# Hybrid transformer layer with top-k attention, gated convolution and squared-ReLU feed-forward

A Trainium2 kernel in Tile, and a series of changes to it. Each change is traced through the code, then its result is given.

The kernel splits fp32 operands into high and low F32R parts with `split` and forms most of its products on PE from two or three matmuls that accumulate in PSUM. It projects the inputs, selects keys per query by a bitwise search in `topk`, and runs softmax attention in `att_softmax` and `att_values`, with the masked scores in SBUF tiles `L`. The feed-forward part is a list of `Step` objects with load, prep, mm and post functions. `run` issues them under `tc.manual_schedule`, with loads six steps ahead and prep three ahead. Tile gives out slots by tag and generates the semaphores from the tracked reads and writes, while the listed engines keep the order of the code.

## The inputs

The reference program's inputs, by name, type and shape:

~~~text
x_prompt: float32 [1, 1024, 1024]
x_sample: float32 [1, 32, 1024]
cache_k: float32 [1, 1, 128, 2, 64]
cache_v: float32 [1, 1, 128, 2, 64]
cache_kidx: float32 [1, 1, 128, 64]
state_conv: float32 [1, 1, 2, 512]
w_in: float32 [1, 1024, 2888]
conv_w: float32 [1, 3, 512]
w_o: float32 [1, 1024, 1024]
ln1_g: float32 [1, 1024]
ln1_b: float32 [1, 1024]
w_ff1: float32 [1, 1024, 4096]
w_ff2: float32 [1, 4096, 1024]
ln2_g: float32 [1, 1024]
ln2_b: float32 [1, 1024]
rel_bias: float32 [32, 8]
~~~

## The kernel

This version passes the check below. Parts that the changes do not touch are left out, as marked.

~~~python
import math
from contextlib import ExitStack
import numpy as np
import concourse.bass as bass
import concourse.tile as tile
from concourse import mybir
from concourse._compat import with_exitstack
F32 = mybir.dt.float32
F32R = mybir.dt.float32r
BF16 = mybir.dt.bfloat16
I32 = mybir.dt.int32
AF = mybir.ActivationFunctionType
OP = mybir.AluOpType
PSUM = bass.MemoryType.PSUM
DRAM = bass.MemoryType.DRAM
T, TP, TS, D = 1056, 1024, 32, 1024
KALL = 1184
CHUNKS = [(0, 384), (384, 384), (768, 288)]
H, Q = 528, 264
QUARTERS = [(792, Q), (528, Q), (264, Q), (0, Q)]
CLASSIC = (14, 30, 15, 31)
PAIRS = [(0, 1, 2, 3, 4), (5, 6, 7, 8, 9), (10, 11, 12, 13)]
IDX_CHUNKS = [(256, 384), (640, 416)]
Q_LO = 256
ALPHA = 2.0 ** 0.25
EPS = 1e-5
TB = 3
SB = 6
LB = 6
PB = 3
MMB, QKB, TRB, PVB = 1, 2, 3, 1
WB, RB = 3, 2
WB2, RB2, XR = 6, 3, 4
NEGP = -(2.0 ** 100)
LOWEST = -(2.0 ** 126)
BIG = 2.0 ** 127
KP = 160
PLAN = (
# ... lines 39 to 48 left out
MID = tuple("w00 w01 w02 x20 w03 w04 l10 l11 l12 x10 w05 w06 w07 l00 f00 f10 f01 l01 f11 l02 x00 tt "
            "f20 f30 f21 f31 f02 f12 f22 f32 f03 f13 f23 f33".split())
def native(t, g2, i0):
    return t == 7
E = mybir.EngineType
ORDERED = {E.DVE, E.Activation, E.Pool, E.PE, E.SP}
def f32(ap):
    return ap.bitcast(F32)
@with_exitstack
def hybrid_layer(ctx, tc, xT, win, wkw, wo, w1, w2, ckT, cv, ckiT, scT, cw, lnp, rb, cst, oh,
                 yT, kT_o, vT_o, kiT_o, pc_o, sc_o):
    nc = tc.nc
    V, S, G, PE = nc.vector, nc.scalar, nc.gpsimd, nc.tensor
    consts = ctx.enter_context(tc.tile_pool(name="consts", bufs=1))
    dram = ctx.enter_context(tc.tile_pool(name="dram", bufs=1, space=DRAM))
    big = ctx.enter_context(tc.tile_pool(name="big", bufs=1))
    area = big.tile([128, 8 * T], F32R, name="area")
    small = ctx.enter_context(tc.tile_pool(name="small", bufs=3))
    early = ExitStack()
    wp = early.enter_context(tc.tile_pool(name="wp", side="right", bufs=WB))
    scr = early.enter_context(tc.tile_pool(name="scr", side="right", bufs=1))
    def new_whl():
        return wp.tile([128, 2, 512], F32R, name="whl")
    def new_wraw():
        return wp.tile([128, 512], F32, name="wraw", bufs=RB)
    phase1 = ExitStack()
    ph = phase1.enter_context(tc.tile_pool(name="ph", bufs=1))
    proj_phase = ExitStack()
    pa = proj_phase.enter_context(tc.tile_pool(name="pa", bufs=1))
    psum = proj_phase.enter_context(tc.tile_pool(name="psum", bufs=1, space=PSUM))
    def mm_ps():
        return psum.tile([128, 512], F32, name="mm", bufs=3)
    def qk_ps():
        return psum.tile([128, 512], F32, name="qk", bufs=4)
    def tr_ps():
        return psum.tile([128, 512], F32, name="tr", bufs=1)
    def split(raw, hi, lo, lo_eng=None, hi_eng=None):
        if hi_eng is None:
            S.activation(hi, raw, AF.Copy)
        else:
            hi_eng.tensor_copy(hi, raw)
        (lo_eng or G).tensor_tensor(lo, raw, f32(hi), op=OP.subtract)
    def load_w(src, K, M):
        his, los = [], []
        for k0 in range(0, K, 4):
            hl = new_whl()
            hi, lo = hl[:, 0, :4 * M], hl[:, 1, :4 * M]
            raw = new_wraw()[:, :4 * M]
            nc.sync.dma_start(raw, src[:, k0 * M:(k0 + 4) * M])
            split(raw, hi, lo)
            for k in range(4):
# ... lines 100 to 102 left out
    def dense(ps, wh, wl, xh, xl, cols):
        K = len(xh)
        for k in range(K):
            a, b = xh[k][:, cols], xl[k][:, cols]
            PE.matmul(ps, wh[k], a, start=(k == 0), stop=False)
            PE.matmul(ps, wh[k], b, start=False, stop=False)
            PE.matmul(ps, wl[k], a, start=False, stop=(k == K - 1))
    def part(o, i, n):
        return area[:, o + i * n:o + i * n + n]
    def tmp(shape, name, dt=F32, bufs=TB):
        n = int(np.prod(shape[1:]))
        t = pa.tile([128, 1200], dt, name=name, tag="t", bufs=bufs)
# ... lines 115 to 118 left out
    def stg(shape, name, dt=F32):
        n = int(np.prod(shape[1:]))
        t = pa.tile([128, 384], dt, name=name, tag="g", bufs=SB)
# ... lines 122 to 125 left out
    def slot(shape, name, dt=F32R):
        n = int(np.prod(shape[1:]))
        t = pa.tile([128, T], dt, name=name, tag="s", bufs=8)
# ... lines 129 to 134 left out
    xt = [big.tile([128, 2, T], F32R, name=f"xh{i}", tag=f"big{i}") for i in range(4)]
# ... lines 136 to 139 left out
    def load_x(k, m, c0, n):
        raw = slot([128, m, n], "xraw", F32)
        nc.sync.dma_start(raw, xsrc[:, k:k + m, c0:c0 + n])
        split(raw, xt[k // 2][:, k % 2:k % 2 + m, c0:c0 + n], xl2[:, k:k + m, c0:c0 + n], lo_eng=V)
# ... lines 144 to 148 left out
    cs = consts.tile([128, 384], F32, name="cs")
    nc.sync.dma_start(cs, cst)
    ident, anti, ones = cs[:, 0:128], cs[:, 128:256], cs[:, 256:384]
    lnw = consts.tile([128, 4, 8], F32, name="lnw")
    nc.scalar.dma_start(lnw, lnp)
    cwt = consts.tile([128, 4, 3], F32, name="cwt")
    nc.scalar.dma_start(cwt, cw)
    eps = consts.tile([128, 1], F32, name="eps")
    V.memset(eps, EPS)
    antir = consts.tile([128, 128], F32R, name="antir")
    S.activation(antir, anti, AF.Copy)
    for c0, n in CHUNKS[1:]:
        for k in range(0, 8, 2):
            load_x(k, 2, c0, n)
    def proj(src, M, chunks, evac, w=None):
        wh, wl = w or load_w(src, 8, M)
        for c0, n in chunks:
# ... lines 166 to 168 left out
    def key_col(c0, n):
        if c0 + n > TP:
            m = TP - c0
            return [(0, m, KP + c0), (m, n - m, 128)]
        return [(0, n, KP + c0)]
    ckr = small.tile([64, 128], F32, name="ckr", bufs=1)
    nc.scalar.dma_start(ckr, ckiT)
    wi = consts.tile([128, 9, 8], F32, name="wi")
    def evac_kw(ps, c0, n):
# ... lines 178 to 180 left out
        for t in range(max(2, c0 // 128), (c0 + n + 127) // 128):
            R = 128 if t < 8 else 32
# ... lines 183 to 196 left out
    def stack_evac(ps, n, even, odd):
        S.activation(even[0:64], ps[0:64, :n], AF.Copy, scale=0.125)
        S.activation(odd[64:128], ps[64:128, :n], AF.Copy, scale=0.125)
        V.scalar_tensor_tensor(even[64:128], ps[0:64, :n], 0.125, f32(even[0:64]), op0=OP.mult, op1=OP.subtract)
        V.scalar_tensor_tensor(odd[0:64], ps[64:128, :n], 0.125, f32(odd[64:128]), op0=OP.mult, op1=OP.subtract)
# ... lines 202 to 204 left out
            def evac_qi(ps, c0, n, j=j):
                o = slice(c0 - Q_LO, c0 - Q_LO + n)
                stack_evac(ps, n, qi[2 * j][:, o], qi[2 * j + 1][:, o])
            proj(win[j], 128, [chunk], evac_qi)
    def key_chunks(N):
        c = (N + 511) // 512
        return [(i * (N // c), N // c) for i in range(c)]
    score = {}
    def scores(t):
        R, N, k0 = (128, (t + 1) * 128, KP) if t < 8 else (32, 160, 0)
        s = ph.tile([128, N], F32, name=f"s{t}")
# ... lines 216 to 235 left out
    rbt = small.tile([32, 8], F32, name="rbt", bufs=1)
# ... lines 237 to 241 left out
    far = small.tile([8, 1], F32, name="far", bufs=1)
# ... lines 243 to 245 left out
    vd = dram.tile([8, 384], F32, name="vd")
    nc.sync.dma_start(vd, vb)
    kh = [ph.tile([128, KALL], F32R, name=f"kh{g}") for g in range(2)]
    kl = [ph.tile([128, KALL], F32R, name=f"kl{g}") for g in range(2)]
# ... lines 250 to 266 left out
    vv = ph.tile([128, 10, 256], F32R, name="vv")
    def v_split(src, i, R):
        v3 = src.rearrange("p (g d) -> p g d", g=2)
        hi = vv[:R, i].rearrange("p (g d) -> p g d", g=4)[:, 0:4:3, :]
        S.activation(hi, v3, AF.Copy)
        V.tensor_tensor(vv[:R, i, 64:192].rearrange("p (g d) -> p g d", g=2), v3, f32(hi), op=OP.subtract)
    def evac_v(ps, c0, n):
# ... lines 274 to 276 left out
        for o in range(0, n, 128):
            R = min(128, n - o)
# ... lines 279 to 287 left out
    for i in range(4):
        gc = {}
        def evac_gc(ps, c0, n, gc=gc):
            gc[c0] = stg([128, n], "gc")
            S.activation(gc[c0], ps[:, :n], AF.Copy)
# ... lines 293 to 296 left out
        def evac_h(ps, c0, n, gc=gc, u=u):
            m = min(n, TP - c0)
            V.tensor_tensor(u[:, 2 + c0:2 + c0 + m], ps[:, :m], gc[c0][:, :m], op=OP.mult)
            if m < n:
                V.tensor_tensor(u[:, TP + 4:T + 4], ps[:, m:n], gc[c0][:, m:n], op=OP.mult)
# ... lines 302 to 307 left out
        def evac_gb(ps, c0, n, u=u, i=i, ch=ch, cl=cl):
            y = stg([128, n], "y")
            m = min(n, TP - c0)
            for o, w, uc in ([(0, m, c0)] if m == n else [(0, m, c0), (m, n - m, TP + 2)]):
                yo = y[:, o:o + w]
                S.activation(yo, u[:, uc:uc + w], AF.Copy, scale=cwt[:, i, 0:1])
                for tap in (1, 2):
                    to = stg([128, n], "tap")[:, o:o + w]
                    S.activation(to, u[:, uc + tap:uc + tap + w], AF.Copy, scale=cwt[:, i, tap:tap + 1])
                    G.tensor_tensor(yo, yo, to, op=OP.add)
            V.tensor_tensor(y, ps[:, :n], y, op=OP.mult)
            split(y, ch[:, c0:c0 + n], cl[:, c0:c0 + n])
        proj(win[8 + 3 * i], 128, CHUNKS, evac_gb)
    qd = dram.tile([8, 128, T], F32R, name="qd")
    for j in range(4):
        def evac_q(ps, c0, n, j=j):
            qe, qo = stg([128, n], "qe", F32R), stg([128, n], "qo", F32R)
            stack_evac(ps, n, qe, qo)
            nc.sync.dma_start(f32(qd[2 * j, :, c0:c0 + n]), f32(qe))
            nc.sync.dma_start(f32(qd[2 * j + 1, :, c0:c0 + n]), f32(qo))
        proj(win[18 + j], 128, CHUNKS, evac_q)
    conv0_h, conv0_l = [part(0, i, 384) for i in range(4)], [part(1536, i, 384) for i in range(4)]
# ... lines 330 to 332 left out
    z = [big.tile([128, 2, T], F32, name=f"z{i}", tag=f"big{i}") for i in range(4)]
    def w_o_conv(d, w, ch, cl, cols, chunk, xr):
        c0, n = chunk
        ps = mm_ps()
        dense(ps[:, :n], *w, ch, cl, cols)
        nc.scalar.dma_start(xr, xT[d * 128:d * 128 + 128, c0:c0 + n])
        V.scalar_tensor_tensor(z[d // 2][:, d % 2, c0:c0 + n], xr, ALPHA, ps[:, :n], op0=OP.mult, op1=OP.add)
    for d in range(8):
        w = load_w(wo[d][:, 0:512], 4, 128)
        for c0, n in CHUNKS[1:]:
            w_o_conv(d, w, conv_h, conv_l, slice(c0, c0 + n), (c0, n), stg([128, n], "xr"))
    def topk(ts, on_act):
        nb = len(ts)
        cand = small.tile([128, nb], I32, name="cand")
        cnt = small.tile([128, nb], F32, name="cnt")
        v = small.tile([128, nb], I32, name="v")
        dims = [(score[t], score[t].shape[0], score[t].shape[1], 256 if t < 8 else 40) for t in ts]
        V.memset(cnt, 0.0)
        def junk(R, N):
            return scr.tile([128, 768], F32, name="junka" if on_act else "junk").bitcast(BF16)[:R, :N]
        def scratch(R, n, name):
            return scr.tile([128, 768], F32, name=name)[:R, :n]
        for b in range(31, -1, -1):
            for i, (s, R, N, k) in enumerate(dims):
                c = 0.0 if b == 31 else f32(cand[:R, i:i + 1])
                if on_act:
                    S.activation(junk(R, N), s, AF.Sign, bias=c, scale=-1.0, accum_out=cnt[:R, i:i + 1])
                else:
                    V.tensor_scalar(junk(R, N), s, c, -float(k), op0=OP.is_ge, op1=OP.add, accum_out=cnt[:R, i:i + 1])
            w = -1.0 if b == 31 else float(1 << b)
            for i in (range(nb) if on_act else [slice(None)]):
                vi, ci, ni = (a[:, i:i + 1] if on_act else a for a in (v, cand, cnt))
                if on_act:
                    V.tensor_scalar(vi, ni, float(dims[i][2] - 2 * dims[i][3]), w, op0=OP.is_gt, op1=OP.mult)
                else:
                    V.tensor_scalar(vi, ni, 0.0, w, op0=OP.is_lt, op1=OP.mult)
                if b == 31:
                    V.tensor_scalar(ci, vi, 0x40000000, None, op0=OP.bitwise_xor)
                elif b and on_act:
                    V.tensor_scalar(ci, ci, vi, 1 << (b - 1), op0=OP.bitwise_xor, op1=OP.bitwise_xor)
                elif b:
                    V.scalar_tensor_tensor(ci, vi, 1 << (b - 1), ci, op0=OP.bitwise_xor, op1=OP.bitwise_xor)
                else:
                    V.tensor_tensor(ci, vi, ci, op=OP.bitwise_xor)
        if on_act:
            up = small.tile([128, 2, nb], F32, name="up", bufs=1)
            for i, (s, R, N, k) in enumerate(dims):
                th = f32(cand[:R, i:i + 1])
                V.tensor_scalar(junk(R, N), s, th, -float(k), op0=OP.is_gt, op1=OP.add, accum_out=cnt[:R, i:i + 1])
# ... lines 382 to 388 left out
            x = small.tile([128, nb], I32, name="x", bufs=1)
# ... lines 390 to 392 left out
        for i, (s, R, N, k) in enumerate(dims):
            th = f32(cand[:R, i:i + 1])
            V.tensor_scalar(junk(R, N), s, th, -float(k), op0=OP.is_gt, op1=OP.add, accum_out=cnt[:R, i:i + 1])
            lim = small.tile([128, 1], F32, name="lim", bufs=1)
            V.tensor_scalar(lim[:R], cnt[:R, i:i + 1], -NEGP, None, op0=OP.mult)
            prev = 0.0
            for c, n in key_chunks(N):
# ... lines 400 to 403 left out
                if c + n < N:
                    carry = small.tile([128, 1], F32, name="carry", bufs=1)
# ... lines 406 to 413 left out
    pb = phase1.enter_context(tc.tile_pool(name="pb", reuse_waits="tile", bufs=1))
    psums = ExitStack()
    psum_m = psums.enter_context(tc.tile_pool(name="psum_m", reuse_waits="tile", bufs=MMB, space=PSUM))
    psum_b = phase1.enter_context(tc.tile_pool(name="psum_b", reuse_waits="tile", bufs=1, space=PSUM))
    def mm_ps():
        return psum_m.tile([128, 512], F32, name="mm_b")
    def st_ps():
        return psum_m.tile([128, 512], F32, name="st_b", bufs=1)
    def qk_ps():
        return psum_b.tile([128, 512], F32, name="qk_b", bufs=QKB)
    def tr_ps():
        return psum_b.tile([128, 512], F32, name="tr_b", bufs=TRB)
    qs_, ao_, done = {}, {}, {}
    def load_q(t, g):
        R = 128 if t < 8 else 32
        qs_[t, g] = pb.tile([128, 4, R], F32R, name="q", bufs=3)
        G.dma_start(qs_[t, g], qd[4 * g:4 * g + 4, :, t * 128:t * 128 + R].rearrange("h p t -> p h t"))
    def pv_ps():
        return psum_b.tile([128, 512], F32, name="pv_b", bufs=PVB)
    hh, hl = [], []
    for g in range(2):
        hh.append(pb.tile([128, 4, 256], F32R, name=f"hh{g}"))
        hl.append(pb.tile([128, 4, 256], F32R, name=f"hl{g}"))
        hr = pb.tile([128, 4, 256], F32, name="hr", tag="pt", bufs=PB)
# ... lines 438 to 442 left out
    edge = consts.tile([128, 256], F32, name="edge")
# ... lines 444 to 446 left out
    def at_part(chunk, lo):
        c0, n = chunk
        o = at_o[c0] + 4 * n * lo
        return area[:, o:o + 4 * n].rearrange("p (k t) -> p k t", k=4)
    def att_softmax(t, g2):
# ... lines 452 to 454 left out
        q = qs_[t, g2 // 2]
        mask = edge[:R, 256 - N:256] if t < 2 else score[t]
        pad = 128 if t == 0 else 0
        g, h0 = g2 // 2, 2 * (g2 % 2)
        chunks = key_chunks(N)
        mn = small.tile([128, 2, 2], F32, name="mn")
        ls = []
        for i in range(2):
            L = pb.tile([128, 1024], F32, name="L", tag="L", bufs=LB)[:R, :N]
            ls.append(L)
            qh = q[:, h0 + i, :]
            for ci, (c, n) in enumerate(chunks):
                ps = qk_ps()
                last = ci == len(chunks) - 1
                w = max(n, 256)
                kc = slice(k0 + c - pad, k0 + c - pad + w)
                PE.matmul(ps[:R, :w], qh, kh[g][:, kc], start=True, stop=False)
                mm = PE.matmul(ps[:R, :w], qh, kl[g][:, kc], start=False, stop=not last)
                if last:
                    PE.matmul(ps[:R, w - 256:w], antir[:, :R], hh[g][:, h0 + i, :], start=False, stop=False)
                    mm = PE.matmul(ps[:R, w - 256:w], antir[:, :R], hl[g][:, h0 + i, :], start=False, stop=True)
                done["QK"] = mm
                V.tensor_tensor_reduce(L[:, c:c + n], ps[:R, pad:pad + n], mask[:, c:c + n], -1.0, -LOWEST,
                                       op0=OP.add, op1=OP.min, accum_out=mn[:R, i, ci:ci + 1])
        sm = small.tile([128, 2], F32, name="sm")
        for h in range(2):
            if len(chunks) == 2:
                V.tensor_scalar(mn[:R, h, 0:1], mn[:R, h, 0:1], mn[:R, h, 1:2], None, op0=OP.min)
            S.activation(ls[h], ls[h], AF.Exp, bias=mn[:R, h, 0:1], scale=-1.0, accum_out=sm[:R, h:h + 1])
        rs = small.tile([128, 2], F32, name="rs")
        V.reciprocal(rs[:R], sm[:R])
        V.tensor_scalar(ls[0], ls[0], rs[:R, 0:1], None, op0=OP.mult)
        S.activation(ls[1], ls[1], AF.Copy, scale=rs[:R, 1:2])
        return ls
    def att_values(t, g2, ls):
        R = 128 if t < 8 else 32
        kts = list(range(t + 1)) if t < 8 else [8, 9]
        g, q0 = g2 // 2, t * 128
        if g2 == 0:
            ao_[t] = pb.tile([128, 4, 128], F32, name="ao")
        ao = ao_[t]
        pv = pv_ps()
        for i0 in range(0, len(kts), 2):
            pair = kts[i0:i0 + 2]
            ps = tr_ps()
            for i, kt in enumerate(pair):
                K = 128 if kt < 9 else 32
                for h in range(2):
                    o = (2 * i + h) * R
                    PE.transpose(ps[:K, o:o + R], ls[h][:, (i0 + i) * 128:(i0 + i) * 128 + K], ident[:R, :R])
            pt = pb.tile([128, 2, 512], F32R, name="pt", tag="pt", bufs=PB)
            for i, K, w in ([(0, 128, 2 * R * len(pair))] if t < 8 else [(0, 128, 2 * R), (1, 32, 2 * R)]):
                o = slice(2 * R * i, 2 * R * i + w)
                if native(t, g2, i0):
                    S.activation(f32(pt[:K, 0, o]), ps[:K, o], AF.Copy)
                    continue
                S.activation(pt[:K, 0, o], ps[:K, o], AF.Copy)
                V.tensor_tensor(pt[:K, 1, o], ps[:K, o], f32(pt[:K, 0, o]), op=OP.subtract)
            for i, kt in enumerate(pair):
                K = 128 if kt < 9 else 32
                o = slice(2 * R * i, 2 * R * i + 2 * R)
                vs = vv[:K, kt, 128 * g:128 * g + 128]
                if native(t, g2, i0):
                    PE.matmul(pv[:, :2 * R], f32(vs), f32(pt[:K, 0, o]), start=(kt == kts[0]), stop=(kt == kts[-1]))
                    continue
                PE.matmul(pv[:, :2 * R], vs, pt[:K, 0, o], start=(kt == kts[0]), stop=False)
                PE.matmul(pv[:, :2 * R], vs, pt[:K, 1, o], start=False, stop=(kt == kts[-1]))
        a, b = slice(64 * g, 64 * g + 64), slice(64 - 64 * g, 128 - 64 * g)
        j = 2 * (g2 % 2)
        o = ao[a, j:j + 2, :R]
        S.activation(o, pv[b, :2 * R].rearrange("p (h q) -> p h q", h=2), AF.Copy)
        V.tensor_tensor(o, pv[a, :2 * R].rearrange("p (h q) -> p h q", h=2), o, op=OP.add)
        if g2 > 1:
            ch = CHUNKS[min(t // 3, 2)]
            k, c = slice(j, j + 2), slice(q0 - ch[0], q0 - ch[0] + R)
            split(ao[:, k, :R], at_part(ch, 0)[:, k, c], at_part(ch, 1)[:, k, c], lo_eng=V if t == 0 else G)
    def w_o_attn(d, c0, n, w=None):
        wh, wl = w or load_w(wo[d][:, 512:1024], 4, 128)
        ps = mm_ps()
        hi, lo = at_part((c0, n), 0), at_part((c0, n), 1)
        dense(ps[:, :n], wh, wl, [hi[:, k] for k in range(4)], [lo[:, k] for k in range(4)], slice(0, n))
        zs = z[d // 2][:, d % 2, c0:c0 + n]
        V.tensor_tensor(zs, ps[:, :n], zs, op=OP.add)
    def wide(name, n):
        return scr.tile([128, 768], F32, name=name).rearrange("p (a b) -> p a b", a=2)[:, :, :n]
    def ln_mean(c0, n, add_eng):
        cols = slice(c0, c0 + n)
        s1 = wide("junk", n)
        for i in range(1, 4):
            add_eng.tensor_tensor(s1, z[0][:, :, cols] if i == 1 else s1, z[i][:, :, cols], op=OP.add)
        mean = st_ps()
        for a in range(2):
            PE.matmul(mean[:, :n], ones, s1[:, a], start=(a == 0), stop=(a == 1))
        return mean
    def ln_var(c0, n, add_eng, mean):
        cols = slice(c0, c0 + n)
        s2 = wide("junka", n)
        for i in range(4):
            zi = z[i][:, :, cols]
            V.tensor_tensor(zi, zi, mean[:, None, :n].to_broadcast([128, 2, n]), op=OP.subtract)
            if i == 0:
                S.activation(s2, zi, AF.Square)
            else:
                sq = wide("tie" if i % 2 else "rank", n)
                S.activation(sq, zi, AF.Square)
                add_eng.tensor_tensor(s2, s2, sq, op=OP.add)
        var = st_ps()
        for a in range(2):
            PE.matmul(var[:, :n], ones, s2[:, a], start=(a == 0), stop=(a == 1))
        return var
    def ln_scale(c0, n, which, var):
        rstd = scr.tile([128, 384], F32, name="rstd")
        S.activation(rstd[:, :n], var[:, :n], AF.Sqrt, bias=eps)
        V.reciprocal(rstd[:, :n], rstd[:, :n])
        for j in range(8):
            zj = z[j // 2][:, j % 2, c0:c0 + n]
            V.scalar_tensor_tensor(zj, zj, lnw[:, 2 * which, j:j + 1], rstd[:, :n], op0=OP.mult, op1=OP.mult)
    def ln(c0, n, which, add_eng):
        mean = ln_mean(c0, n, add_eng)
        ln_scale(c0, n, which, ln_var(c0, n, add_eng, mean))
    def conv_job(d):
        w = load_w(wo[d][:, 0:512], 4, 128)
        w_o_conv(d, w, conv0_h, conv0_l, slice(0, 384), CHUNKS[0],
                 scr.tile([128, 768], F32, name="tie")[:, :384])
    st = {}
    def job(name):
        if name == "tt":
# ... lines 582 to 585 left out
        elif kind == "w":
            w_o_attn(d, *CHUNKS[c], w=w_first[d] if c == 0 and d < 3 else None)
        elif kind == "t":
            topk((d,), True)
# ... lines 590 to 612 left out
    wp2 = ctx.enter_context(tc.tile_pool(name="wp2", reuse_waits="tile", bufs=1))
    ff = ctx.enter_context(tc.tile_pool(name="ff", reuse_waits="tile", bufs=1))
    psum2 = psums.enter_context(tc.tile_pool(name="psum2", reuse_waits="tile", bufs=6, space=PSUM))
    class Ring:
        def __init__(self, *parts, n):
            self.parts = [t[:, o + i * n:o + i * n + n] for t, o, m in parts for i in range(m)]
            self.at = -1
        def next(self):
            self.at += 1
            return self.parts[self.at % len(self.parts)]
    whl_ring = Ring((wp2.tile([128, WB2 * 1024], F32R, name="whl2"), 0, WB2), n=1024)
    wraw_ring = Ring((wp2.tile([128, RB2 * 512], F32, name="wraw2"), 0, RB2), n=512)
    xraw_t = wp2.tile([128, XR * H], F32, name="xraw2")
    xraw, r_ring = Ring((xraw_t, 0, XR), n=H), Ring((xraw_t, 0, 2 * XR), n=Q)
    B = 8 * H
    def part_tile(tag, dt, name):
        return (right[0] if tag == "t3" else ff).tile([128, B], dt, name=name, tag=tag)
    def new_whl():
        return whl_ring.next().rearrange("p (a b) -> p a b", a=2)
    def new_wraw():
        return wraw_ring.next()
    def mm_ps():
        return psum2.tile([128, 512], F32, name="mm2")
    def form_part(t, o=0):
        return t[:, o:o + B].rearrange("p (a k t) -> p a k t", a=2, k=4)
    bt = {n: part_tile(n, F32R, f"b{n}") for n in ("11", "21", "22", "12")}
    xf = {n: form_part(t) for n, t in bt.items()}
    zd = dram.tile([8, 128, T], F32, name="zd")
    hd = dram.tile([14, 7, 128, H], F32, name="hd")
    he = dram.tile([4, 128, T], F32, name="he")
    def x1_part(k, c0, n):
        b = xf[f"{1 + k // 4}{1 + c0 // H}"]
        o = c0 % H
        return b[:, 0, k % 4, o:o + n], b[:, 1, k % 4, o:o + n]
# ... lines 647 to 669 left out
    def combine_x1():
        early.close()
        rp = ctx.enter_context(tc.tile_pool(name="rp", side="right", reuse_waits="tile", bufs=1))
        right.append(rp)
        right.append(rp.tile([128, 4096], F32, name="at"))
# ... lines 675 to 678 left out
        def split_sum(name, i, raw, eng):
            hi = xf[name][:, 0, 2 * i:2 * i + 2]
            S.activation(hi, raw, AF.Copy)
            eng.tensor_tensor(xf[name][:, 1, 2 * i:2 * i + 2], raw, f32(hi), op=OP.subtract)
# ... lines 683 to 697 left out
    acc_pool = ctx.enter_context(tc.tile_pool(name="acc", reuse_waits="tile", bufs=4, space=PSUM))
    def new_acc():
        return acc_pool.tile([128, 2, 512], F32, name="acc")[:, :, :Q]
    def halves(ap):
        return ap.rearrange("p (c t) -> p c t", c=2)
    def split_w(raw):
        hl = new_whl()
        split(raw, hl[:, 0], hl[:, 1])
        return hl
    def add_w(a, b, op):
        s = new_wraw()[:, :512]
        V.tensor_tensor(s, a, b, op=op)
        return s
    def three(ps, wh, wl, xhi, xlo, start, stop, more=False):
        PE.matmul(ps, wh, xhi, start=start, stop=False, skip_group_check=more)
        PE.matmul(ps, wh, xlo, start=False, stop=False, skip_group_check=more)
        PE.matmul(ps, wl, xhi, start=False, stop=stop, skip_group_check=more)
    class Step:
        def __init__(self, load=(), prep=(), mm=(), post=()):
            self.load, self.prep, self.mm, self.post = [list(a) for a in (load, prep, mm, post)]
    rings = [big.tile([128, 4, H], F32, name=f"ring{i}", tag=f"big{i}") for i in range(4)]
    at = right[1]
    aw = {n: Ring((at, 1024 * i, 2), n=512) for i, n in enumerate(("11", "21", "22", "12"))}
    def ff1_steps(p):
# ... lines 722 to 724 left out
        def load(name):
            def f():
                j, o = (16 * (name[0] == "2") + p, 512 * (name[1] == "2"))
                A[name] = aw[name].next()
                nc.sync.dma_start(A[name], w1[j][:, o:o + 512])
            return f
        def step(loads, form, to, xn, post):
            hl = []
            first = to.islower()
# ... lines 734 to 743 left out
        def s1():
            S_[1] = add_w(A["21"], A["22"], OP.add)
            return S_[1]
        def s2():
            S_[2] = add_w(s1(), A["11"], OP.subtract)
            return S_[2]
        def e1(a):
            S.activation(halves(X), a, AF.Copy)
        def e6(b):
            V.tensor_tensor(halves(X), b, halves(X), op=OP.add)
        def e5(c):
            V.tensor_tensor(halves(Y), c, halves(X), op=OP.add)
        def e7(d):
            V.tensor_tensor(halves(Y), d, halves(Y), op=OP.add)
            V.scalar_tensor_tensor(Y, Y, 0.0, Y, op0=OP.max, op1=OP.mult)
            nc.sync.dma_start(hd[p, 2], Y)
        def e2(a):
            S.activation(halves(W), a, AF.Relu)
            V.tensor_tensor(halves(W), a, halves(W), op=OP.mult)
            nc.sync.dma_start(hd[p, 0], W)
# ... lines 764 to 790 left out
    FORM = {"11": 0, "21": 1, "22": 2, "t1": 3, "t2": 4, "t3": 5, "t4": 6}
# ... lines 792 to 815 left out
    def load_z(i):
        def f():
            z.append(big.tile([128, 2, T], F32, name=f"zz{i}", tag=f"big{i}"))
            nc.sync.dma_start(z[i], zd[2 * i:2 * i + 2].rearrange("j p t -> p j t"))
        return f
    def z_half(d, half):
        return z[d // 2][:, d % 2, half * H:half * H + H]
    def hidden_raw():
        return xraw.next()
    def keep(accs, ci, first):
        for d in range(4):
            if ci == 0 and first:
                S.activation(halves(rings2["u"].parts[d]), accs[d], AF.Copy)
            else:
                V.tensor_tensor(halves(rings2["u"].parts[d]), accs[d], halves(rings2["u"].parts[d]), op=OP.add)
    def add_z(m, half, scaled=False):
        def f(accs):
            for d in range(4):
                zs = halves(z_half(4 * m + d, half))
                if scaled:
                    V.scalar_tensor_tensor(zs, zs, ALPHA, accs[d], op0=OP.mult, op1=OP.add)
                else:
                    V.tensor_tensor(zs, accs[d], zs, op=OP.add)
        return f
    def fold(d, m, half, eng):
        def f():
            zs = z_half(4 * m + d, half)
            eng.tensor_tensor(zs, zs, rings2["u"].parts[d], op=OP.add)
        return f
    def ff2_chunk(ci, pairs):
        A, n1, n2, accs = {}, {}, {}, {}
        def load_a(name, p):
            def f():
                t = ring2(name).next()
                nc.sync.dma_start(t, w2[16 * (name[1] == "2") + p, :, 512 * (name[0] == "2"):][:, :512])
                A[name, p] = t
            return f
        def form_s2(p):
# ... lines 854 to 856 left out
            return n2[p]
        def product(loads, form, to, xn, post):
            first = to.islower()
            to = to.lower()
# ... lines 861 to 863 left out
                def load_x(p=p, got=got):
                    got["x"] = hidden_raw()
                    nc.sync.dma_start(got["x"], hd[p, FORM[xn]])
# ... lines 867 to 883 left out
            return out
        def by_features(form, xn, place, post, groups, lo_eng):
            got = {p: {} for p in pairs}
            def load(p):
                def f():
                    got[p]["raw"] = hidden_raw()
                    nc.sync.dma_start(got[p]["raw"], hd[p, FORM[xn]])
                return f
            def make(p):
                def f():
                    got[p]["form"] = form(p)
                return f
            def prep(*ps):
                def f():
                    for p in ps:
                        if "form" not in got[p]:
                            make(p)()
                    for p in ps:
                        w, x = place(pairs.index(p))
                        split(got[p]["raw"], *x, lo_eng=lo_eng(pairs.index(p)))
                        split(got[p]["form"], *w)
                        got[p]["w"], got[p]["x"] = w, x
# ... lines 906 to 918 left out
        def new_pair():
            hl = new_whl()
            return hl[:, 0], hl[:, 1]
        def new_x():
            hl = xhl.next().rearrange("p (a b) -> p a b", a=2)
            return hl[:, 0], hl[:, 1]
        late = []
        def place5(i):
            return new_pair(), new_x()
# ... lines 928 to 933 left out
        def post5(d, acc, cs):
            for m in (1, 0):
                zs = halves(z_half(4 * m + d, 1))
                V.tensor_tensor(zs, acc, zs, op=OP.add)
        def post3(d, acc, cs):
            for c in cs:
                zs = z_half(d, 1)[:, c * Q:c * Q + Q]
                V.tensor_tensor(zs, acc[:, c], zs, op=OP.add)
# ... lines 942 to 954 left out
        return P1, P2, P6, P7, P4, P5, P3
    def run(steps, ahead, ahead_load):
        n, prepared = len(steps), 0
        for i in range(-ahead_load, n):
            if i + ahead_load < n:
                for f in steps[i + ahead_load].load:
                    f()
            while prepared < min(n, i + ahead + 1):
                for f in steps[prepared].prep:
                    f()
                prepared += 1
            if i >= 0:
                for f in steps[i].mm + steps[i].post:
                    f()
# ... lines 969 to 971 left out
        def load():
            got.append(ring2("ln").parts[e])
            nc.sync.dma_start(got[0], he[e, :, half * H:half * H + H])
        def prep():
            hi, lo = (area[:, i * H:i * H + H] for i in (4 * e + 2 * half, 4 * e + 2 * half + 1))
            split(got[0], hi, lo, lo_eng=V)
            eh[e, half] = hi, lo
# ... lines 979 to 982 left out
        def load():
            got.append(ring2("ln").parts[e][:, :512])
            nc.sync.dma_start(got[0], w2[CLASSIC[e], :, m * 512:m * 512 + 512])
# ... lines 986 to 992 left out
    def classic(d, half, c, ps):
        cols = slice(c * Q, c * Q + Q)
        o = d % 4 * 128
        for e in range(4):
            wh, wl = ew[e, d // 4]
            xhi, xlo = eh[e, half]
            three(ps, wh[:, o:o + 128], wl[:, o:o + 128], xhi[:, cols], xlo[:, cols], e == 0, e == 3)
    def unit(tag):
        return ring2("ln").parts[("s1", "s2", "sqa", "sqb", "rstd").index(tag)].rearrange("p (a b) -> p a b", a=2)
    def small_sum(pairs):
        ps = new_acc()[:, 0]
        for i, (a, b) in enumerate(pairs):
            PE.matmul(ps, a, b, start=(i == 0), stop=(i == len(pairs) - 1))
        return ps
    def scaled(c0, n, rstd, parts, eng):
        for i in parts:
            zi = z[i][:, :, c0:c0 + n]
            eng.tensor_tensor(zi, zi, rstd[:, None].to_broadcast([128, 2, n]), op=OP.mult)
    def out(c0, n, parts):
        for j in [2 * i + a for i in parts for a in range(2)]:
            zj = z[j // 2][:, j % 2, c0:c0 + n]
            S.activation(zj, zj, AF.Identity, scale=lnw[:, 2, j:j + 1], bias=lnw[:, 3, j:j + 1])
            nc.sync.dma_start(yT[j * 128:j * 128 + 128, c0:c0 + n], zj)
    def ln2_parts(c0, n, eng):
        cols = slice(c0, c0 + n)
        got = {}
        def total(i):
            def f():
                got["s1"] = unit("s1")
                G.tensor_tensor(got["s1"], z[0][:, :, cols] if i == 1 else got["s1"], z[i][:, :, cols], op=OP.add)
            return f
        def centre():
            mean = small_sum([(ones, got["s1"][:, a]) for a in range(2)])
            got["s2"] = unit("s2")
            for i in range(4):
                zi = z[i][:, :, cols]
                V.tensor_tensor(zi, zi, mean[:, None].to_broadcast([128, 2, n]), op=OP.subtract)
                if i == 0:
                    S.activation(got["s2"], zi, AF.Square)
                else:
                    sq = unit("sqa" if i % 2 else "sqb")
                    S.activation(sq, zi, AF.Square)
                    G.tensor_tensor(got["s2"], got["s2"], sq, op=OP.add)
        def root():
            var = small_sum([(ones, got["s2"][:, a]) for a in range(2)])
            got["rstd"] = unit("rstd")[:, 0]
            S.activation(got["rstd"], var, AF.Sqrt, bias=eps)
            V.reciprocal(got["rstd"], got["rstd"])
        return [total(1), total(2), total(3), centre, root, lambda: scaled(c0, n, got["rstd"], range(2), eng),
                lambda: scaled(c0, n, got["rstd"], range(2, 4), eng)] + [lambda i=i: out(c0, n, (i,)) for i in range(4)]
    def plain_step(q, d):
        got = []
        def mm():
            got.append(new_acc()[:, 0])
            classic(d, q // 2, q % 2, got[0])
        def post():
            zs = z_half(d, q // 2)[:, q % 2 * Q:q % 2 * Q + Q]
            V.tensor_tensor(zs, got[0], zs, op=OP.add)
        return Step(mm=[mm], post=[post])
    def plain(q):
        return [plain_step(q, d) for d in range(8)]
    def last_quarter():
        c0, n = H + Q, Q
        cols = slice(c0, c0 + n)
        got = {}
        steps = plain(3)
        def ztile(d):
            return z[d // 2][:, d % 2, cols]
        def centre(d, e):
            e.tensor_tensor(ztile(d), ztile(d), got["off"], op=OP.add)
        def square(d):
            sq = got["sq"] = unit("sqa" if d % 2 else "sqb")[:, 0]
            sums = got["sums"]
            S.activation(sums[:, 1] if d == 0 else sq, ztile(d), AF.Square)
            if 0 < d < 7:
                V.tensor_tensor(sums[:, 0], ztile(0) if d == 1 else sums[:, 0], ztile(d), op=OP.add)
                V.tensor_tensor(sums[:, 1], sums[:, 1], sq, op=OP.add)
        def offset():
            mid = small_sum([(ones, z[0][:, a, cols]) for a in range(2)])
            got["off"] = n2_ring.parts[0][:, :Q]
            S.activation(got["off"], mid, AF.Copy, scale=-4.0)
            for i in range(4, 8):
                centre(i, G)
        def begin(*ds):
            if ds[0] == 0:
                got["sums"] = unit("s1")
            for i in ds:
                centre(i, V)
                square(i)
        def end():
            sums = got["sums"]
            mean = small_sum([(ones, sums[:, 0]), (ones, ztile(7))])
            var = small_sum([(ones, sums[:, 1]), (ones, got["sq"])])
            mean2 = unit("s2")[:, 0]
            S.activation(mean2, mean, AF.Square)
            pair = unit("rstd")
            mean1, rstd = pair[:, 0], pair[:, 1]
            S.activation(mean1, mean, AF.Copy)
            for i in range(4):
                zi = z[i][:, :, cols]
                e, m = (V, mean) if i < 2 else (G, mean1)
                e.tensor_tensor(zi, zi, m[:, None].to_broadcast([128, 2, n]), op=OP.subtract)
                if i == 0:
                    V.tensor_tensor(mean2, var, mean2, op=OP.subtract)
                    S.activation(rstd, mean2, AF.Sqrt, bias=eps)
                if i == 1:
                    V.reciprocal(rstd, rstd)
            for i, e in ((0, V), (3, G), (1, V), (2, V)):
                scaled(c0, n, rstd, (i,), e)
                out(c0, n, (i,))
        steps[1].post.append(offset)
        steps[2].post.append(lambda: begin(0, 1))
        steps[3].post.append(lambda: begin(2, 3))
        for d in range(4, 8):
            steps[d].post.append(lambda d=d: square(d))
        steps[7].post.append(end)
        return steps
    steps = [st for p in range(14) for st in ff1_steps(p)]
    n = len(steps)
    for ci, pairs in enumerate(PAIRS):
        P1, P2, P6, P7, P4, P5, P3 = ff2_chunk(ci, pairs)
        if ci < len(PAIRS) - 1:
            steps += P1 + P2 + P7 + P4 + P6 + P5 + P3
        else:
            steps += P1 + P2 + P6 + P7 + P4
    for i in range(4):
        steps[n + (-1, 0, 8, 9)[i]].load.append(load_z(i))
    for j in range(8):
        load, prep = classic_x(j % 4, j // 4)
        steps[n + 36 + 4 * j].load.append(load)
        steps[n + 36 + 4 * j].prep.append(prep)
    for j in range(4):
        d = (j + 3) % 4
        P4[j].post[:0] = [fold(d, 1, 0, V), fold(d, 1, 1, G)]
    qs = [plain(0), plain(1), plain(2), last_quarter()]
    P4[0].post.append(fold(3, 0, 1, V))
    for d in range(3):
        P4[1 + d].post.insert(0, fold(d, 0, 1, V))
    (load5, _, prep5, step5), (load3, make3, prep3, step3) = P5, P3
    M5 = [step5(d, (0, 1)) for d in range(4)]
    M3 = [[step3(d, (c,)) for d in range(4)] for c in range(2)]
    steps += qs[0] + qs[1] + M5 + M3[0] + qs[2] + M3[1] + qs[3]
    for j in range(4):
        if j < 3:
            qs[0][4 + j].post.append(make3[j])
        for m, st in enumerate((P4[j], qs[0][j])):
            load, prep = classic_w(j, m)
            st.load.append(load)
            st.prep.append(prep)
        qs[0][5 + j // 2].load.append(load5[j])
        qs[1][3 + j].prep.append(prep5[j])
        M5[1 + j // 2].load.append(load3[j])
    for f, st in zip(prep3, (M5[3], M3[0][0], M3[0][1])):
        st.prep.append(f)
    for q, eng, when in ((0, G, (qs[1][2], qs[1][7], M5[3], M3[0][0], M3[0][0], M3[0][1], M3[0][2], M3[0][3])),
                         (1, V, (M3[0][1], qs[2][5], M3[1][0], M3[1][2], M3[1][1], M3[1][2], M3[1][3], qs[3][0])),
                         (2, G, (M3[1][1], qs[3][3], qs[3][4], qs[3][5], qs[3][5], qs[3][6], qs[3][6], qs[3][7]))):
        when = (qs[q][3], qs[q][5], qs[q][7]) + when
        for f, st in zip(ln2_parts(q * Q, Q, eng), when):
            st.post.append(f)
    with tc.manual_schedule(engines=ORDERED):
        run(steps, 3, 6)
def _consts():
    cst = np.zeros((128, 384), np.float32)
    cst[:, 0:128] = np.eye(128)
    cst[:, 128:256] = np.eye(128)[::-1]
    cst[:, 256:384] = 1.0 / D
    rel = np.arange(384) - 255
    n = np.abs(rel)
    large = 8 + sum((n >= e).astype(np.int64) for e in (12, 16, 23, 32, 46, 64, 91))
    bucket = np.where(rel > 0, 16, 0) + np.where(n < 8, n, large)
    oh = (np.arange(32)[:, None] == bucket[None, :]).astype(np.float32)
    return cst, oh
def _tiles(w, cols):
    k = w.shape[0] // 128
    return w[:, cols].reshape(k, 128, -1).transpose(1, 0, 2).reshape(128, -1)
def _layout(i):
    w = i["w_in"][0]
# ... lines 1171 to 1198 left out
_OUTS = [(D, T), (128, T), (128, T), (64, T), (128, 4, 2), (128, 4, 2)]
def kernel(**inputs):
# ... lines 1201 to 1204 left out
    for name, a in _layout({k: np.asarray(v) for k, v in inputs.items()}).items():
        a = np.ascontiguousarray(a)
        arrays[f"in_{name}_dram"] = a
        args.append(nc.dram_tensor(f"in_{name}_dram", a.shape, mybir.dt.from_np(a.dtype), kind="ExternalInput").ap())
    for i, shape in enumerate(_OUTS):
        args.append(nc.dram_tensor(f"out_{i}_dram", shape, F32, kind="ExternalOutput").ap())
# ... lines 1211 to 1214 left out
    def rows(a):
        return np.ascontiguousarray(a.T)
    def conv(a):
        return np.ascontiguousarray(a.transpose(2, 1, 0).reshape(1, 1, 2, 512))
# ... lines 1219 to 1223 left out
~~~

## The check

Each version is built for the chip and then run in the instruction-level simulator with its race detector on. The run must end, and the outputs must be finite and agree with the reference within bounds. A version can fail by a data race (a PSUM bank conflict among them), a semaphore race, a deadlock, NaN or inf, wrong values, a read of memory that it has not written, or a refusal by the build. The simulator fills memory that was never written with NaN and refuses most reads of bytes that still belong to an earlier tile. Tile gives a tile its slot at its first write; tiles of one tag take their slots in the order in which the code first writes them, while other ready work may be reordered; a deadlock over slots is found when the kernel is built.

## Change 1, to the kernel above

~~~diff
--- before.py
+++ after.py
@@ -474,16 +474,16 @@
                     PE.matmul(ps[:R, w - 256:w], antir[:, :R], hh[g][:, h0 + i, :], start=False, stop=False)
                     mm = PE.matmul(ps[:R, w - 256:w], antir[:, :R], hl[g][:, h0 + i, :], start=False, stop=True)
                 done["QK"] = mm
-                V.tensor_tensor_reduce(L[:, c:c + n], ps[:R, pad:pad + n], mask[:, c:c + n], -1.0, -LOWEST,
-                                       op0=OP.add, op1=OP.min, accum_out=mn[:R, i, ci:ci + 1])
+                V.tensor_tensor_reduce(L[:, c:c + n], ps[:R, pad:pad + n], mask[:, c:c + n], -1.0,
+                                       mn[:R, i, 0:1] if ci else -LOWEST, op0=OP.add, op1=OP.min,
+                                       accum_out=mn[:R, i, ci:ci + 1])
         sm = small.tile([128, 2], F32, name="sm")
         for h in range(2):
-            if len(chunks) == 2:
-                V.tensor_scalar(mn[:R, h, 0:1], mn[:R, h, 0:1], mn[:R, h, 1:2], None, op0=OP.min)
-            S.activation(ls[h], ls[h], AF.Exp, bias=mn[:R, h, 0:1], scale=-1.0, accum_out=sm[:R, h:h + 1])
+            S.activation(ls[h], ls[h], AF.Exp, bias=mn[:R, h, len(chunks) - 1:len(chunks)], scale=-1.0,
+                         accum_out=sm[:R, h:h + 1])
         rs = small.tile([128, 2], F32, name="rs")
         V.reciprocal(rs[:R], sm[:R])
-        V.tensor_scalar(ls[0], ls[0], rs[:R, 0:1], None, op0=OP.mult)
+        G.tensor_scalar(ls[0], ls[0], rs[:R, 0:1], None, op0=OP.mult)
         S.activation(ls[1], ls[1], AF.Copy, scale=rs[:R, 1:2])
         return ls
     def att_values(t, g2, ls):
@@ -546,18 +546,16 @@
         for a in range(2):
             PE.matmul(mean[:, :n], ones, s1[:, a], start=(a == 0), stop=(a == 1))
         return mean
+    def centred(c0, n, i, mean):
+        zi = z[i][:, :, c0:c0 + n]
+        V.tensor_tensor(zi, zi, mean[:, None, :n].to_broadcast([128, 2, n]), op=OP.subtract)
+        sq = wide(("junka", "tie", "rank", "tie")[i], n)
+        S.activation(sq, zi, AF.Square)
+        return sq
     def ln_var(c0, n, add_eng, mean):
-        cols = slice(c0, c0 + n)
-        s2 = wide("junka", n)
-        for i in range(4):
-            zi = z[i][:, :, cols]
-            V.tensor_tensor(zi, zi, mean[:, None, :n].to_broadcast([128, 2, n]), op=OP.subtract)
-            if i == 0:
-                S.activation(s2, zi, AF.Square)
-            else:
-                sq = wide("tie" if i % 2 else "rank", n)
-                S.activation(sq, zi, AF.Square)
-                add_eng.tensor_tensor(s2, s2, sq, op=OP.add)
+        s2 = centred(c0, n, 0, mean)
+        for i in range(1, 4):
+            add_eng.tensor_tensor(s2, s2, centred(c0, n, i, mean), op=OP.add)
         var = st_ps()
         for a in range(2):
             PE.matmul(var[:, :n], ones, s2[:, a], start=(a == 0), stop=(a == 1))
~~~

The change seeds the second chunk's minimum in `att_softmax` from the first, takes the `AF.Exp` bias from the last chunk's column, scales `ls[0]` on `G`, and moves `ln_var`'s centring and squaring into `centred`. Two things are to be checked: whether `mn[:R, i, len(chunks) - 1]` holds the minimum over all chunks, and whether each `wide` buffer in `centred` keeps its squares until `add_eng` has read them.

`key_chunks(N)` makes `(N + 511) // 512` chunks, and `L` is 1024 columns wide, so there are one or two; `mn` of shape `[128, 2, 2]` has a column for each. At `ci` = 0 the reduce starts from `-LOWEST` and writes column 0. At `ci` = 1 it starts from `mn[:R, i, 0:1]` and writes column 1, and Tile tracks that read after write on `V`. Column 1 is then the minimum of both chunks, and with one chunk `len(chunks) - 1` is 0, so the bias column covers all keys. `G.tensor_scalar` touches only `ls[0]` and `rs`, which lie in SBUF.

`scr` has `bufs=1`, and `centred` takes "junka", "tie", "rank", "tie". Only "tie" repeats. The loop issues the add for `i` = 1 before it calls `centred` for `i` = 3, so the second tile's `S.activation` waits for a release that depends on that add. The add needs only `s2` and the first "tie", both already issued, so the wait ends with the squares read. `s2` keeps "junka" through the `var` matmuls.

Verdict: it passes the check.

Result: the version passed the check.

## Change 2, to the kernel above

This one passes the check and is taken as given; some later changes start from it.

~~~diff
--- before.py
+++ after.py
@@ -1061,12 +1061,21 @@
         def centre(d, e):
             e.tensor_tensor(ztile(d), ztile(d), got["off"], op=OP.add)
         def square(d):
-            sq = got["sq"] = unit("sqa" if d % 2 else "sqb")[:, 0]
+            if d > 3:
+                got[d] = unit("sqa" if d % 2 else "sqb")[:, d // 2 % 2]
+                S.activation(got[d], ztile(d), AF.Square)
+                return
+            sq = unit("sqa" if d % 2 else "sqb")[:, 0]
             sums = got["sums"]
             S.activation(sums[:, 1] if d == 0 else sq, ztile(d), AF.Square)
-            if 0 < d < 7:
+            if d:
                 V.tensor_tensor(sums[:, 0], ztile(0) if d == 1 else sums[:, 0], ztile(d), op=OP.add)
                 V.tensor_tensor(sums[:, 1], sums[:, 1], sq, op=OP.add)
+        def total(d):
+            if d == 3:
+                got["stats"] = new_acc()
+            for i, a in enumerate((got["sums"][:, 0], got["sums"][:, 1]) if d == 3 else (ztile(d), got[d])):
+                PE.matmul(got["stats"][:, i], ones, a, start=(d == 3), stop=(d == 7))
         def offset():
             mid = small_sum([(ones, z[0][:, a, cols]) for a in range(2)])
             got["off"] = n2_ring.parts[0][:, :Q]
@@ -1080,9 +1089,7 @@
                 centre(i, V)
                 square(i)
         def end():
-            sums = got["sums"]
-            mean = small_sum([(ones, sums[:, 0]), (ones, ztile(7))])
-            var = small_sum([(ones, sums[:, 1]), (ones, got["sq"])])
+            mean, var = got["stats"][:, 0], got["stats"][:, 1]
             mean2 = unit("s2")[:, 0]
             S.activation(mean2, mean, AF.Square)
             pair = unit("rstd")
@@ -1097,14 +1104,24 @@
                     S.activation(rstd, mean2, AF.Sqrt, bias=eps)
                 if i == 1:
                     V.reciprocal(rstd, rstd)
-            for i, e in ((0, V), (3, G), (1, V), (2, V)):
-                scaled(c0, n, rstd, (i,), e)
-                out(c0, n, (i,))
+            for i in range(4):
+                scaled(c0, n, rstd, (i,), V)
+                zi = z[i][:, :, cols]
+                for a in range(2):
+                    j = 2 * i + a
+                    g, b = lnw[:, 2, j:j + 1], lnw[:, 3, j:j + 1]
+                    if i < 3:
+                        S.activation(zi[:, a], zi[:, a], AF.Identity, scale=g, bias=b)
+                    else:
+                        V.tensor_scalar(zi[:, a], zi[:, a], g, b, op0=OP.mult, op1=OP.add)
+                nc.sync.dma_start(yT[i * 256:i * 256 + 256, c0:c0 + n].rearrange("(a p) t -> p a t", a=2), zi)
         steps[1].post.append(offset)
         steps[2].post.append(lambda: begin(0, 1))
         steps[3].post.append(lambda: begin(2, 3))
         for d in range(4, 8):
             steps[d].post.append(lambda d=d: square(d))
+        for d in range(3, 8):
+            steps[min(d + 1 + (d == 3), 7)].post.append(lambda d=d: total(d))
         steps[7].post.append(end)
         return steps
     steps = [st for p in range(14) for st in ff1_steps(p)]
@@ -1123,11 +1140,12 @@
         steps[n + 36 + 4 * j].prep.append(prep)
     for j in range(4):
         d = (j + 3) % 4
-        P4[j].post[:0] = [fold(d, 1, 0, V), fold(d, 1, 1, G)]
+        P4[j].post[:0] = [fold(d, 1, 0, V)]
     qs = [plain(0), plain(1), plain(2), last_quarter()]
-    P4[0].post.append(fold(3, 0, 1, V))
+    P4[0].post += [fold(3, m, 1, V) for m in range(2)]
     for d in range(3):
-        P4[1 + d].post.insert(0, fold(d, 0, 1, V))
+        for m in range(2):
+            qs[0][2 * d + m].post.append(fold(d, m, 1, V))
     (load5, _, prep5, step5), (load3, make3, prep3, step3) = P5, P3
     M5 = [step5(d, (0, 1)) for d in range(4)]
     M3 = [[step3(d, (c,)) for d in range(4)] for c in range(2)]
~~~

## Change 3, on top of change 2

~~~diff
--- before.py
+++ after.py
@@ -1051,6 +1051,7 @@
         return Step(mm=[mm], post=[post])
     def plain(q):
         return [plain_step(q, d) for d in range(8)]
+    last_out = []
     def last_quarter():
         c0, n = H + Q, Q
         cols = slice(c0, c0 + n)
@@ -1104,6 +1105,8 @@
                     S.activation(rstd, mean2, AF.Sqrt, bias=eps)
                 if i == 1:
                     V.reciprocal(rstd, rstd)
+            for f in last_out:
+                f()
             for i in range(4):
                 scaled(c0, n, rstd, (i,), V)
                 zi = z[i][:, :, cols]
@@ -1114,7 +1117,7 @@
                         S.activation(zi[:, a], zi[:, a], AF.Identity, scale=g, bias=b)
                     else:
                         V.tensor_scalar(zi[:, a], zi[:, a], g, b, op0=OP.mult, op1=OP.add)
-                nc.sync.dma_start(yT[i * 256:i * 256 + 256, c0:c0 + n].rearrange("(a p) t -> p a t", a=2), zi)
+                    (nc.scalar if i == 2 else nc.sync).dma_start(yT[j * 128:j * 128 + 128, c0:c0 + n], zi[:, a])
         steps[1].post.append(offset)
         steps[2].post.append(lambda: begin(0, 1))
         steps[3].post.append(lambda: begin(2, 3))
~~~

The change replaces each two-block output DMA of `last_quarter` with one per block, issues those of `i == 2` from `nc.scalar`, and adds a loop over a new list `last_out`. Two things are to be checked: whether each DMA waits for the final write of `zi[:, a]` on its engine under `manual_schedule`, and whether row block `j` of `yT` matches `zi[:, a]`.

Inside the loop over `a`, the code issues the last write of `zi[:, a]` and then its DMA: `S.activation` for `i` < 3, `V.tensor_scalar` for `i` = 3. Tile records a read after write on those bytes and makes the issuing queue wait for that write's completion. For `i == 2` the DMA sits on the Activation queue behind its own `S.activation`. The queue order alone would not cover it, but the tracked dependency does. Every data wait points to an instruction earlier in the code, so with the fixed orders on SP and Activation these waits cannot close a circle. `last_out` is empty here, so its loop issues nothing.

The replaced DMA mapped `zi[p, a]` to row `i * 256 + a * 128 + p`. With `j = 2 * i + a` the new row is `j * 128 + p`, the same number. `j` runs over 0 to 7, so eight blocks of 128 cover rows 0 to 1023. `c0` = 792 and `n` = 264 end at 1056, which is `T`.

Verdict: it passes the check.

Result: the version passed the check.

## Change 4, on top of change 3

~~~diff
--- before.py
+++ after.py
@@ -1167,10 +1167,13 @@
         st.prep.append(f)
     for q, eng, when in ((0, G, (qs[1][2], qs[1][7], M5[3], M3[0][0], M3[0][0], M3[0][1], M3[0][2], M3[0][3])),
                          (1, V, (M3[0][1], qs[2][5], M3[1][0], M3[1][2], M3[1][1], M3[1][2], M3[1][3], qs[3][0])),
-                         (2, G, (M3[1][1], qs[3][3], qs[3][4], qs[3][5], qs[3][5], qs[3][6], qs[3][6], qs[3][7]))):
+                         (2, G, (M3[1][1], qs[3][2], qs[3][2], qs[3][3], qs[3][4], qs[3][5], None, None))):
         when = (qs[q][3], qs[q][5], qs[q][7]) + when
         for f, st in zip(ln2_parts(q * Q, Q, eng), when):
-            st.post.append(f)
+            if st is None:
+                last_out.append(f)
+            else:
+                st.post.append(f)
     with tc.manual_schedule(engines=ORDERED):
         run(steps, 3, 6)
 def _consts():
~~~

The change issues the third quarter's `root`, `scaled` and first two `out` parts at earlier `qs[3]` steps and moves its last two `out` parts into `end` through `last_out`. Two things are to be checked: whether `unit("s2")` and `unit("rstd")` keep that quarter's values until `root` and both `scaled` calls have read them, and whether the deferred parts write their `yT` rows from fully scaled `z`.

`centre` fills `unit("s2")` at `M3[1][1]`, and `root` now reads it at `qs[3][2]`. In between, the second quarter only scales and writes out, with its last read of `unit("rstd")` at `M3[1][2]`. `begin(0, 1)` stands before `root` in the post list of `qs[3][2]`, but it takes "s1", "sqa" and "sqb". `root` writes `unit("rstd")`; the two `scaled` calls read it at `qs[3][2]` and `qs[3][3]`. `end`, at `qs[3][7]`, is the next to take "s2" and "rstd", and Tile orders its writes after those reads. Both values live long enough.

`ln2_parts` returns 11 functions, and `when` has 3 + 8 entries. The two `None` entries meet `out` for `i` = 2 and 3, and `last_out` is filled before `run` starts. `end` calls both after `scaled` for `range(2, 4)` ran at `qs[3][3]`, and Tile makes each `S.activation` wait for that `G` write. They write rows 512 to 1023; `qs[3][4]` and `qs[3][5]` cover rows 0 to 511, from fully scaled `z`.

Verdict: it passes the check.

Result: the version passed the check.

## Change 5, on top of change 2

~~~diff
--- before.py
+++ after.py
@@ -1051,6 +1051,7 @@
         return Step(mm=[mm], post=[post])
     def plain(q):
         return [plain_step(q, d) for d in range(8)]
+    last_out = []
     def last_quarter():
         c0, n = H + Q, Q
         cols = slice(c0, c0 + n)
@@ -1104,17 +1105,9 @@
                     S.activation(rstd, mean2, AF.Sqrt, bias=eps)
                 if i == 1:
                     V.reciprocal(rstd, rstd)
-            for i in range(4):
-                scaled(c0, n, rstd, (i,), V)
-                zi = z[i][:, :, cols]
-                for a in range(2):
-                    j = 2 * i + a
-                    g, b = lnw[:, 2, j:j + 1], lnw[:, 3, j:j + 1]
-                    if i < 3:
-                        S.activation(zi[:, a], zi[:, a], AF.Identity, scale=g, bias=b)
-                    else:
-                        V.tensor_scalar(zi[:, a], zi[:, a], g, b, op0=OP.mult, op1=OP.add)
-                nc.sync.dma_start(yT[i * 256:i * 256 + 256, c0:c0 + n].rearrange("(a p) t -> p a t", a=2), zi)
+            for i, e in ((0, V), (3, G), (1, V), (2, V)):
+                scaled(c0, n, rstd, (i,), e)
+                out(c0, n, (i,))
         steps[1].post.append(offset)
         steps[2].post.append(lambda: begin(0, 1))
         steps[3].post.append(lambda: begin(2, 3))
@@ -1164,10 +1157,13 @@
         st.prep.append(f)
     for q, eng, when in ((0, G, (qs[1][2], qs[1][7], M5[3], M3[0][0], M3[0][0], M3[0][1], M3[0][2], M3[0][3])),
                          (1, V, (M3[0][1], qs[2][5], M3[1][0], M3[1][2], M3[1][1], M3[1][2], M3[1][3], qs[3][0])),
-                         (2, G, (M3[1][1], qs[3][3], qs[3][4], qs[3][5], qs[3][5], qs[3][6], qs[3][6], qs[3][7]))):
+                         (2, G, (M3[1][1], qs[3][2], qs[3][2], qs[3][3], qs[3][4], qs[3][5], None, None))):
         when = (qs[q][3], qs[q][5], qs[q][7]) + when
         for f, st in zip(ln2_parts(q * Q, Q, eng), when):
-            st.post.append(f)
+            if st is None:
+                last_out.append(f)
+            else:
+                st.post.append(f)
     with tc.manual_schedule(engines=ORDERED):
         run(steps, 3, 6)
 def _consts():
~~~

The change restores the `scaled` and `out` loop in `end`, issues the third quarter's later layer-norm parts at earlier `qs[3]` steps, and appends its last two `out` parts to a new list `last_out`. Two things are to be checked: whether every row of `yT` in that quarter's columns is written, and whether `unit("rstd")` keeps that quarter's values until both its `scaled` calls have read them.

`ln2_parts(2 * Q, Q, G)` returns 11 functions, the last four being `out` for `i` = 0 to 3. Zipped with `when`, `out` for `i` = 0 and 1 lands on `qs[3][4]` and `qs[3][5]`, and those for `i` = 2 and 3 meet `None`. The branch `last_out.append(f)` stores these two. `last_out` is a new name, and the diff holds only its creation and this append. The loop in `end` calls `scaled` and `out` with its own `c0` = 792, so it never runs the stored functions.

The two `out` calls are therefore never issued. They would have written blocks `j` = 4 to 7, which is rows 512 to 1023 of `yT`, in columns 528 to 791. Those 512 by 264 elements keep the simulator's NaN fill.

`unit("rstd")` is sound: `root` writes it at `qs[3][2]`, the `scaled` calls read it at `qs[3][2]` and `qs[3][3]`, and `end` takes it at `qs[3][7]`. The output is not finite because half of that quarter is never stored.

Verdict: it produces NaN or inf.

Result: the version produced NaN or inf.

~~~text
output 0 (1, 1024, 1024): relative error nan (under 2e-2 is asked for); farthest at (0, 528, 512): nan for 0.2734682857990265; 135168 of 1048576 elements are not finite
output 1 (1, 32, 1024): relative error 9.298e-07 (under 2e-2 is asked for); farthest at (0, 7, 85): 9.380409240722656 for 9.38042163848877
output 2 (1, 1, 1024, 2, 64): relative error 4.314e-07 (under 2e-2 is asked for); farthest at (0, 0, 707, 0, 58): -0.8452327251434326 for -0.845237135887146
output 3 (1, 1, 1024, 2, 64): relative error 4.323e-07 (under 2e-2 is asked for); farthest at (0, 0, 397, 0, 0): -3.331573009490967 for -3.3315696716308594
output 4 (1, 1, 1024, 64): relative error 4.293e-07 (under 2e-2 is asked for); farthest at (0, 0, 853, 38): -1.3924182653427124 for -1.3924214839935303
[cut]
~~~
